# A change to a kernel

A Trainium2 kernel in raw Bass. Each change is traced through the code before it is run; then its result is given, and at the end why.

## The inputs

From the reference program:

~~~python
D_MODEL = 1024
BATCH = 1
SEQ = 256
DEPTH = 1
N_MIXERS = 4
HEAD_DIM = 64
N_Q_HEADS = D_MODEL // HEAD_DIM
N_KV_HEADS = 4
GQA_GROUP = N_Q_HEADS // N_KV_HEADS
ATTN_Q_DIM = N_Q_HEADS * HEAD_DIM
ATTN_KV_DIM = N_KV_HEADS * HEAD_DIM
ATTN_IN_DIM = ATTN_Q_DIM + 2 * ATTN_KV_DIM
SWA_WINDOW = 128
SWA_BLOCK = 128
MOBA_BLOCK = 256
MOBA_TOP_K = 3
MOBA_Q_CHUNK = 64
GLA_HEADS = 4
GLA_KEY_DIM = D_MODEL // (2 * GLA_HEADS)
GLA_VAL_DIM = D_MODEL // GLA_HEADS
GLA_GATE_RANK = 16
GLA_GATE_TEMP = 16.0
GLA_IN_DIM = 2 * GLA_HEADS * GLA_KEY_DIM + 2 * GLA_HEADS * GLA_VAL_DIM + GLA_GATE_RANK
HGRN_EXPAND = 128
HGRN_HEADS = D_MODEL // HGRN_EXPAND
HGRN_KEY_DIM = HGRN_EXPAND
HGRN_VAL_DIM = D_MODEL // HGRN_HEADS
HGRN_IN_DIM = 4 * D_MODEL
LIN_CHUNK = 64
D_FF = ((8 * D_MODEL + 3 * 256 - 1) // (3 * 256)) * 256
RMS_EPS = 1e-6
DEPTH_2 = 2
N_EVEN = (DEPTH_2 + 1) // 2
N_ODD = DEPTH_2 // 2
A_WIDTH = D_MODEL // 2
A_HEADS = 4
A_HEAD_DIM = A_WIDTH // A_HEADS
C_NOPE = 64
def setup_inputs(seed=0):
    out = dict(first_inputs(seed))
    for name, value in second_inputs(seed + 1).items():
        if name != "x":
            out[name + "_2"] = value
    return out
def setup_inputs(seed=0):
    import zlib
    import numpy as np
    out = dict(_drawn_inputs(seed))
    spreads = {}
    factors = {'norm_mix': 3.932,
     'norm_ffn': 3.049,
     'ab_norm_2': 3.131,
     'ab_head_g_2': 8.0,
     'ab_v_g_2': 6.694,
     'ab_bs_2': 6.406,
     'c_norm_2': 8.0,
     'c_q_g_2': 8.0,
     'c_kv_g_2': 8.0,
     'ffn_norm_2': 2.67,
     'final_norm_2': 2.84}
    for name, (base, spread) in spreads.items():
        noise = np.random.default_rng([zlib.crc32(name.encode()), seed]).standard_normal(out[name].shape)
        drawn = base * np.exp(spread * noise) if base else spread * noise
        out[name] = __import__('jax').numpy.asarray(drawn.astype(out[name].dtype))
    for name, factor in factors.items():
        out[name] = (out[name] * factor).astype(out[name].dtype)
    return out
~~~

## The kernel

This version passes the check below. Parts that the changes do not touch are left out, as marked.

~~~python
import math
from contextlib import ExitStack
import concourse.bass as bass
from concourse import mybir
F32 = mybir.dt.float32
F32R = mybir.dt.float32r
I32 = mybir.dt.int32
ALU = mybir.AluOpType
ACT = mybir.ActivationFunctionType
AX = mybir.AxisListType.X
P = 128
SEQ = 256
NT = SEQ // P
DM = 1024
KT = DM // P
EPS = 1e-6
NQH, NKV, HD = 16, 4, 64
SWA_COLS = P + 2 * P
# ... lines 19 to 21 left out
CW = 256
# ... lines 23 to 26 left out
BG = 4
# ... lines 28 to 37 left out
SLOTS = 4
# ... lines 39 to 41 left out
        self.index, self.slot, self.use, self.prev, self.shape = index, slot, use, prev, shape
# ... lines 43 to 46 left out
    at = [0]
    sched = {}
    def add(phase, shape, slot=None):
# ... lines 50 to 73 left out
    at[0] = 0
# ... lines 75 to 99 left out
def build(nc, t_in, out):
# ... lines 101 to 103 left out
    with ctx:
# ... lines 105 to 113 left out
        x_norm = sb("x_norm", [P, NT, DM])
        xT_hi = sb("xT_hi", [P, NT, KT, P], F32R)
        xT_lo = sb("xT_lo", [P, NT, KT, P], F32R)
# ... lines 117 to 119 left out
        ident = sb("ident", [P, P])
        swap = sb("swap", [P, P])
        sel = sb("sel", [AH, AH, P])
        wsT = sb("wsT", [P, BG, P])
        bs_all = sb("bs_all", [P, BG, P])
        dist = sb("dist", [P, SWA_COLS])
# ... lines 126 to 136 left out
        sinks = sb("sinks", [P, NQH])
# ... lines 138 to 148 left out
        def take(parts, *shape):
            n = math.prod(shape)
            a = arena[0:parts, used[0]:used[0] + n]
            used[0] += n
            assert used[0] <= ARENA, used[0]
            if len(shape) == 1:
                return a
            names = "abcd"[:len(shape)]
            return a.rearrange(f"p ({' '.join(names)}) -> p {' '.join(names)}",
                               **{names[i]: shape[i] for i in range(len(shape))})
# ... lines 159 to 162 left out
        prows = take(48, P)
        ws = take(P, BG, P)
# ... lines 165 to 177 stand in the diff
        warm = arena[:, ARENA - P:ARENA]
        assert used[0] <= ARENA - P
# ... lines 180 to 184 left out
        ab_u = take(P, BG, SEQ)
        ab_vb = take(P, NT, BG * P)
# ... lines 187 to 251 left out
        psum = ctx.enter_context(nc.psum_tensor("bank", [P, 8, 512], F32))
        bank = [psum[:, i] for i in range(8)]
        S = {n: ctx.enter_context(nc.semaphore(n)) for n in (
            "hi_done lo_done mm_done acc_done head_loaded head_hi head_lo x0_loaded x1_loaded sinks_loaded small_loaded ws_loaded pos_loaded "
            "gain_loaded cgain_loaded consts_ready dist_step "
            "resid_ready ssq_ready rstd_ready xn_ready t_psum xTh_ready xTl_ready "
            "params_psum params_ready wsT_psum wsT_ready rope_angle rope_ready "
            "act_chain dve_chain pool_chain ab_uh ab_ul ab_r2_ready ab_rc_ready ab_diag_ready ab_R_psum ab_scaled "
            "warm_ready gain_rows_loaded gain_cols_psum gain_cols_ready "
# ... lines 261 to 267 stand in the diff
            "h_sumsq h_rstd hn_ready hT_psum ab_full ab_hi ab_lo pads_ready "
            "c_in0_done c_ssq c_var_ready c_rstd c_cn_ready c_kr4_ready c_csT_ready c_t_psum c_xh c_xl c_cs_psum c_cs_ready "
# ... lines 270 to 292 left out
        xn_order = [(n, t) for n in (0, 1, 3, 2, 4, 5, 6, 7) for t in range(NT)]
        turn = {nt: i + 1 for i, nt in enumerate(norm_order)}
# ... lines 295 to 301 stand in the diff
        def xn_turn(n, t, j):
            return 2 * xn_order.index((n, t)) + 1 + j - 2 * NT
        def quarter(first, second, t, q):
            i = 4 * t + q
            return S[(first, second)[i % 2]], i // 2 + 1
# ... lines 307 to 338 left out
        def _(sp):
            sp.dma_start(x_res[:, 0], t_in["x"][0, 0:P]).then_inc(S["x0_loaded"], 16)
            def small_inputs():
                sp.dma_start(pos_i[:], t_in["positions_2"][0].rearrange("(t p) -> p t", p=P),
                              allow_slow_non_contiguous=True).then_inc(S["pos_loaded"], 16)
                sp.dma_start(sinks[:], t_in["swa_sinks"].broadcast_to([P, NQH])).then_inc(S["sinks_loaded"], 16)
# ... lines 345 to 349 left out
                sp.dma_start(ws[:], t_in["ab_ws_2"][0].rearrange("g t s -> t g s")).then_inc(S["ws_loaded"], 16)
                sp.dma_start(bs_all[:],
                              t_in["ab_bs_2"].broadcast_to([P, BG, P])).then_inc(S["ws_loaded"], 16)
# ... lines 353 to 363 left out
            for i, ch in zip((5, 4, 0, 1, 2, 3), sched["swa_in"]):
                if ch.index == 0:
                    for q, done in enumerate((S["head_loaded"], S["head1_loaded"], S["head2_loaded"], loaded[ch.slot])):
                        k = slice(2 * q, 2 * q + 2)
                        sp.dma_start(view(w_raw, ch)[:, k], cols(w, i * CW, CW)[:, k]).then_inc(done, 16)
# ... lines 369 to 426 left out
            for t in range(NT):
                for j in range(2):
                    sp.wait_ge(S["xn_ready"], xn_turn(7, t, j))
                    sp.dma_start(o[:, t, HALF_D[j]], x_norm[:, t, HALF_D[j]]).then_inc(S["out_stored"], 16)
# ... lines 431 to 434 left out
        def _(pool):
            chain = [0]
            def step(ins):
                chain[0] += 1
                ins.then_inc(S["pool_chain"], 1)
                pool.wait_ge(S["pool_chain"], chain[0])
# ... lines 441 to 443 left out
            def norm(*order):
# ... lines 445 to 464 left out
            pool.tensor_copy(swa_rb, rstd[:].unsqueeze(2).broadcast_to([P, NT, P])).then_inc(S["swa_rb_ready"], 1)
# ... lines 466 to 469 left out
            step(pool.iota(dist[:, 0:P], pattern=[[-1, P]], base=0, channel_multiplier=1,
                           allow_small_or_imprecise_dtypes=True))
            step(pool.iota(dist[:, P:3 * P], pattern=[[-1, 2 * P]], base=P, channel_multiplier=1,
                           allow_small_or_imprecise_dtypes=True))
            for at, sign, op in ((0, -1, ALU.is_ge), (P, 1, ALU.is_gt), (2 * P, -1, ALU.is_ge)):
                d = dist[:, at:at + P]
# ... lines 476 to 481 stand in the diff
            next_gain(1)
# ... lines 483 to 519 left out
            pool.dma_start(c_gain[:, 0:QL], t_in["c_q_g_2"].broadcast_to([P, QL])).then_inc(S["cgain_loaded"], 16)
            pool.dma_start(c_gain[:, QL:QL + KVL], t_in["c_kv_g_2"].broadcast_to([P, KVL])).then_inc(S["cgain_loaded"], 16)
# ... lines 522 to 531 left out
            for n in range(QUADS):
# ... lines 533 to 535 left out
                pool.tensor_copy(c_rdx, c_rden[:, :, 4 * n:4 * n + 4].unsqueeze(3).broadcast_to([P, NT, 4, CV])).then_inc(S["c_rdx_ready"], 1)
            norm((7, 0), (7, 1))
        @block.scalar
        def _(act):
            chain = [0]
            def step(ins):
                chain[0] += 1
                ins.then_inc(S["act_chain"], 1)
                act.wait_ge(S["act_chain"], chain[0])
            act.dma_start(gain_rows[:], t_in["norm_mix"][0].rearrange("(k c) -> k c", c=P)).then_inc(S["gain_rows_loaded"], 16)
            split = [0]
            def high(ch, it=0, stride=0):
# ... lines 548 to 550 left out
                act.activation(view(w_hi, ch), view(w_raw, ch), ACT.Copy).then_inc(S["hi_done"], 1)
# ... lines 552 to 558 left out
            def high_upto(index):
                while split[0] < min(index, n_chunks):
                    high(order[split[0]])
                    split[0] += 1
# ... lines 563 to 578 left out
            def transposed_high(n, t, halves=(0, 1)):
                for half in halves:
                    act.wait_ge(S["t_psum"], 4 * n + 2 * t + half + 1)
                    act.activation(xT_hi[:, t, 4 * half:4 * half + 4, :].rearrange("p k c -> p (k c)"),
                                   bank[2 * t + half][:], ACT.Copy).then_inc(S["xTh_ready"], 1)
            def enter(use, n, early, then):
                sum_squares(n, 0)
                transposed_high(use, 0, (0,))
                sum_squares(n, 1, (0,))
                transposed_high(use, 0, (1,))
                sum_squares(n, 1, (1,))
                high_upto(early)
                transposed_high(use, 1)
                high_upto(then)
# ... lines 593 to 604 left out
            def head_high(ch, at, ready, done):
                act.wait_ge(ready, 16)
                act.activation(view(w_hi, ch)[:, at], view(w_raw, ch)[:, at], ACT.Copy).then_inc(done, 1)
# ... lines 608 to 615 left out
            for half in range(2):
                head_high(c[1], slice(4 * half, 4 * half + 4), loaded[1], S["hi_done"] if half else S["head_hi"])
            split[0] = 2
            high_upto(3)
            sum_squares(0, 0)
            sum_squares(0, 1)
            high_upto(SLOTS)
            act.wait_ge(S["mm_done"], c[0].index + 1)
            act.wait_ge(S["rstd_ready"], NT)
            for t in range(NT):
# ... lines 626 to 666 stand in the diff
                act.wait_ge(S["mm_done"], ch.index + 1 + 3 * it)
                act.activation(ff_act[:], bank[0][:].rearrange("p (a b) -> p a b", a=2),
                               ACT.Silu).then_inc(S["ff1_sg"], 1)
            def hidden_high(i, it=0, buf=0):
                act.wait_ge(S["ff1_h"], i + 1 + it)
                act.activation(ff_hi[buf][:], ff_h[:], ACT.Copy).then_inc(S["ff1_hi"], 1)
            def first_hidden_high(transposed, count, ready):
                act.wait_ge(S[transposed], count)
                act.activation(ff_hi[0][:], bank[2][:].rearrange("p (a b) -> p a b", a=2), ACT.Copy).then_inc(S[ready], 1)
# ... lines 676 to 700 left out
            def plain_high(t):
                for half in range(2):
                    act.wait_ge(S["t_psum"], 4 * 2 + 2 * t + half + 1)
                    act.activation(uT_hi[:, t, 4 * half:4 * half + 4, :].rearrange("p k c -> p (k c)"),
                                   bank[2 * t + half][:], ACT.Copy).then_inc(S["ab_uh"], 1)
            def scaled_high(t, half):
                act.wait_ge(S["ab_scaled"], 2 * t + half + 1)
                act.activation(xT_hi[:, t, 4 * half:4 * half + 4, :].rearrange("p k c -> p (k c)"),
                               bank[2 * t + half][:], ACT.Copy).then_inc(S["xTh_ready"], 1)
# ... lines 710 to 724 left out
            def token_factors():
# ... lines 726 to 751 left out
            act.activation(g_raw, bank[0][0:16, 0:SEQ], ACT.Identity, bias=gate_b[:]).then_inc(S["g_raw_ready"], 1)
# ... lines 753 to 756 left out
            act.wait_ge(S["params_ready"], 1)
# ... lines 758 to 761 left out
            act.activation(g_w, g_w, ACT.Ln, bias=1.0).then_inc(S["g_ln_ready"], 1)
            def pairs(i):
                return bank[AB_BANK[i]][:].rearrange("p (a b) -> p a b", a=2)
            for i in range(4):
                ch = c[5 + i]
                act.wait_ge(S["mm_done"], ch.index + 1)
                act.activation(ab_pad[:, 2 * i:2 * i + 2, 2:2 + SEQ], pairs(5 + i), ACT.Copy).then_inc(S["qk_padded"], 1)
# ... lines 769 to 781 left out
            def decay_weights(h):
                act.wait_ge(S["nM_psum"], h + 1)
                b = bank[h % 2]
                for d, t, src, at in ((0, 0, 0, 0), (0, 1, P, 2 * P), (1, 0, SEQ, 0), (1, 1, SEQ, P)):
                    n = SEQ if (d, t) in ((0, 0), (1, 1)) else P
                    act.activation(ab_e[:, h % 2, d, at:at + n], b[:, src:src + n], ACT.Exp,
                                   bias=ab_t[:, t, d, h:h + 1]).then_inc(S["e_exp"], 1)
            def numerators(h):
                for d in range(2):
                    act.wait_ge(S["num_psum"], 2 * h + d + 1)
                    act.activation(ab_num[:, d, h], bank[4 + d][:, 0:2 * (AD + 1)].rearrange("p (t v) -> p t v", t=NT),
                                   ACT.Copy).then_inc(S["num_ready"], 1)
# ... lines 794 to 901 left out
            def query_tiles(n):
                act.wait_ge(S["c_qn_psum"], n + 1)
                act.activation(c_qn[:, 2 * n:2 * n + 2, :].rearrange("p a b -> p (a b)"), bank[QN_BANK[n]][:],
                               ACT.Copy, scale=-SCALE).then_inc(S["c_qn_ready"], 1)
            def rope_raw(j):
                act.wait_ge(S["mm_done"], sched["c_uq"][2 * j + 1].index + 1)
                act.activation(c_raw[:, j], bank[QR_BANK[j]][:], ACT.Copy).then_inc(S["c_raw_ready"], 1)
            kv, q, o = sched["c_ukv"], sched["c_uq"], sched["c_out"]
# ... lines 910 to 921 left out
            act.activation(c_cs.rearrange("p a b -> p (a b)"), bank[1][:], ACT.Copy, scale=-SCALE).then_inc(S["c_cs_ready"], 1)
# ... lines 923 to 935 left out
            act.activation(c_kr, bank[4][:, 0:SEQ], ACT.Copy).then_inc(S["c_krT_ready"], 1)
# ... lines 937 to 940 left out
            def probabilities(p):
# ... lines 942 to 944 left out
                for e in range(2):
                    h = 2 * p + e
                    for t in range(NT):
                        at = slice(t * SEQ, (t + 1) * SEQ)
                        act.activation(c_p[:, p % 2, e, at], bank[score_bank(p, e)][:, at], ACT.Exp, scale=-1.0,
                                       bias=c_nm[:, p, e, t:t + 1], accum_out=c_sum[:, t, h:h + 1]).then_inc(S["c_probs"], 1)
            def denominators(n):
# ... lines 952 to 954 left out
                act.activation(c_R, bank[1][:], ACT.Copy).then_inc(S["c_R_ready"], 1)
            def output_high(n):
                act.wait_ge(S["c_of_ready"], n + 1)
                act.activation(xT_hi[:, :, 2 * n:2 * n + 2, :], features(c_of), ACT.Copy).then_inc(S["c_oh"], 1)
# ... lines 959 to 979 left out
        def _(dve):
            chain = [0]
            def step(ins):
                chain[0] += 1
                ins.then_inc(S["dve_chain"], 1)
                dve.wait_ge(S["dve_chain"], chain[0])
# ... lines 986 to 998 left out
            def low_upto(index):
                while split[0] < min(index, n_chunks):
                    low(order[split[0]])
                    split[0] += 1
# ... lines 1003 to 1015 left out
            def add_residual(n, t, js=(0, 1)):
                for j in js:
# ... lines 1018 to 1028 left out
                    else:
                        ins = dve.tensor_tensor(x_res[:, t, d], x_res[:, t, d], bank[4 + 2 * t + j][:], ALU.add)
# ... lines 1031 to 1043 stand in the diff
                d = HALF_D[j]
                dve.wait_ge(S["gain_loaded"], 16 * n)
                dve.wait_ge(S["resid_ready"], 4 * additions[n] + 2 * t + j + 1)
                dve.tensor_tensor(x_norm[:, t, d], x_res[:, t, d], gain[:, n % 2, d], ALU.mult).then_inc(S["xn_ready"], 1)
# ... lines 1048 to 1110 left out
            for a in range(2):
                dve.tensor_copy(swap.rearrange("p (j a i) -> p j a i", a=2, i=HALF)[:, :, a],
                                ident.rearrange("p (j a i) -> p j a i", a=2, i=HALF)[:, :, 1 - a]).then_inc(S["swap_ready"], 1)
# ... lines 1114 to 1119 left out
            for half in range(2):
                h = slice(64 * half, 64 * half + 64)
                R = swa_R[h, :].unsqueeze(1).broadcast_to([64, 2, SEQ])
                for dst in range(2):
                    last = dve.tensor_tensor(k_dst[64 * dst:64 * dst + 64, :, half, :], k_ps[h, :, :], R, ALU.mult)
            last.then_inc(S["swa_k_ready"], 1)
            def queries(i):
                dve.wait_ge(S["mm_done"], c[2 + i].index + 1)
                dve.scalar_tensor_tensor(out=swa_qT[:, 2 * i:2 * i + 2, :],
                                         in0=bank[(6, 7, 4, 5)[i]][:].rearrange("p (a b) -> p a b", a=2), scalar=HD ** -0.5,
# ... lines 1130 to 1198 stand in the diff
                dve.wait_ge(S["mm_done"], ch.index + 1 + 3 * it)
# ... lines 1200 to 1202 left out
                dve.tensor_tensor(ff_lo[buf][:], ff_h[:], ff_hi[buf][:].bitcast(F32), ALU.subtract).then_inc(S["ff1_lo"], 1)
            def first_hidden_low(high, count, ready):
# ... lines 1205 to 1211 stand in the diff
                              ALU.mult).then_inc(S["ff1_h"], 1)
            first_hidden_low("ff1_hi", 1, "ff1_lo")
            low_upto(c[4].index + 1)
# ... lines 1215 to 1233 left out
            def both_gained(t, j):
                d = HALF_D[j]
                dve.wait_ge(S["resid_ready"], 4 * additions[2] + 2 * t + j + 1)
                dve.tensor_tensor(x_norm[:, t, d], x_res[:, t, d], both_gains[:, d], ALU.mult).then_inc(S["xn_ready"], 1)
# ... lines 1238 to 1276 left out
            dve.wait_ge(S["params_ready"], 1)
# ... lines 1278 to 1320 left out
            dve.tensor_reduce(ab_ss[:], ab_sq[:], axis=AX, op=ALU.add).then_inc(S["vb_sumsq"], 1)
# ... lines 1322 to 1330 left out
            def full_low(j):
                dve.wait_ge(S["ab_hi"], j + 1)
                k = ab_slot[j]
                dve.tensor_tensor(xT_lo[:, :, k, :], ab_cv[:, j, :].rearrange("p (t c) -> p t c", t=NT),
                                  xT_hi[:, :, k, :].bitcast(F32), ALU.subtract).then_inc(S["ab_lo"], 1)
            weighted_scores(0)
            dve.wait_ge(S["vb_rstd"], 1)
            dve.tensor_tensor(vb, vb, ab_rs.unsqueeze(2).broadcast_to([P, 8, P]), ALU.mult).then_inc(S["vn_ready"], 1)
# ... lines 1339 to 1355 left out
            def sumsq_of_outputs(p):
                hs = slice(2 * p, 2 * p + 2)
# ... lines 1358 to 1378 left out
            def normalised_outputs(p):
                hs = slice(2 * p, 2 * p + 2)
# ... lines 1381 to 1552 left out
            def maxima(p):
                dve.wait_ge(S["c_scores"], p + 1)
                b = score_bank(p, 0)
                dve.tensor_reduce(c_nm[:, p].rearrange("p e t -> p (e t)"), psum[:, b:b + 2].rearrange("p b (t k) -> p (b t) k", t=NT),
                                  axis=AX, op=ALU.min).then_inc(S["c_nmax"], 1)
            def reciprocals(n):
                dve.wait_ge(S["c_probs"], 8 * (n + 1))
                hs = slice(4 * n, 4 * n + 4)
                dve.reciprocal(c_rden[:, :, hs], c_sum[:, :, hs]).then_inc(S["c_rden_ready"], 1)
# ... lines 1562 to 1606 left out
        def _(pe):
# ... lines 1608 to 1613 left out
            def feature_major(ch, dst, between=None):
                hi, lo = view(w_hi, ch), view(w_lo, ch)
                n = ch.shape[1]
                for f in range(max(1, n // P)):
                    w = min(n, P)
                    o = dst[0:w, f * SEQ:(f + 1) * SEQ].rearrange("p (t c) -> p t c", t=NT)
                    if f == 1 and between:
                        between()
                    for k in range(KT):
                        if ch.index == 1 and f == 0 and k == KT // 2:
                            arrived(ch)
                        last = product(o, hi[:, k, f * w:(f + 1) * w], lo[:, k, f * w:(f + 1) * w],
                                       xT_hi[:, :, k, :], xT_lo[:, :, k, :], k == 0, k == KT - 1)
                last.then_inc(S["mm_done"], 1)
            def token_major(ch, dst, kts=KT, k0=0, ts=(0, 1), tile0=None, low_count=None, at=()):
                hi, lo = view(w_hi, ch), view(w_lo, ch)
                for t in ts:
                    for k in range(kts):
                        if low_count and k % 4 == 0:
                            pe.wait_ge(S["xTl_ready"], low_count + k // 4)
                        for kk, action in at:
                            if k == kk:
                                action()
                        last = product(dst[t], xT_hi[:, t, k0 + k, :], xT_lo[:, t, k0 + k, :], hi[:, k, :], lo[:, k, :],
                                       k == 0, k == kts - 1)
                    if t == 0 and tile0:
# ... lines 1640 to 1652 stand in the diff
                            last = product(bank[4 + 2 * t + j][:], stat_hi(t, k), stat_lo(t, k),
                                           hi[:, k, 512 * j:512 * j + 512], lo[:, k, 512 * j:512 * j + 512],
# ... lines 1655 to 1661 stand in the diff
                accumulate(ch, lambda t, k: xT_hi[:, t, 2 * i + k, :], lambda t, k: xT_lo[:, t, 2 * i + k, :], **more)
            def transpose_tile(t, n=None, halves=(0, 1)):
                for half in halves:
                    if n is not None:
                        pe.wait_ge(S["xn_ready"], xn_turn(n, t, half))
                    for k in range(4):
                        kk = 4 * half + k
                        last = pe.transpose(bank[2 * t + half][:, k * P:(k + 1) * P],
                                            x_norm[:, t, kk * P:(kk + 1) * P], ident[:])
                    last.then_inc(S["t_psum"], 1)
            def enter(use, n, visits, before_last=None):
                if n in (0, 3):
                    transpose_tile(0, n)
                if n in DEFERRED:
                    visits[0](0, low_count=4 * use + 1, at=((5, lambda: transpose_tile(1, n, (0,))), (7, lambda: transpose_tile(1, n, (1,)))))
                else:
                    visits[0](0, low_count=4 * use + 1)
                    transpose_tile(1, n)
                for visit in visits[1:]:
                    visit(0)
                for visit in visits:
                    if before_last and visit is visits[-1]:
                        before_last()
                    if visit is visits[0]:
                        visit(1, low_count=4 * use + 3)
                    else:
                        visit(1)
# ... lines 1689 to 1713 left out
            pe.transpose(bank[6][:, 0:KT], gain_rows[:], ident[0:KT, 0:KT]).then_inc(S["gain_cols_psum"], 1)
# ... lines 1715 to 1745 left out
            feature_major(c[1], bank[4])
            def token_factors():
                pe.wait_ge(S["swa_rb_ready"], 1)
# ... lines 1749 to 1843 stand in the diff
                pe.wait_ge(S["ff1_lo"], i + 1 + it)
                accumulate(ch, lambda t, k: ff_hi[buf][:, k, t * P:(t + 1) * P],
                           lambda t, k: ff_lo[buf][:, k, t * P:(t + 1) * P], **more)
            def gate(ch, i, it=0, **more):
                arrived(ch, it, 3)
                pe.wait_ge(S["ff1_sg"], i + it)
                feature_major(ch, bank[0], **more)
            enter(1, 1, [by_tile(c[0], halves(0)), by_tile(c[1], halves(1))])
            gate(c[2], 1, between=hidden_transposes("ff1_h", 1, "ff1_t"))
# ... lines 1853 to 1968 left out
            pe.wait_ge(S["sp_read"], BG)
# ... lines 1970 to 2066 left out
            def feature_tile(dst, hi, lo, tiles, j):
                for k in range(tiles.stop - tiles.start):
                    kk = tiles.start + k
# ... lines 2070 to 2226 left out
~~~

## The check

Each version is built for the chip and then run in the instruction-level simulator with its race detector on. The run must end, and the outputs must be finite and agree with the reference within bounds. A version can fail by a data race, a semaphore race, a deadlock, NaN or inf, wrong values, a read of memory that it has not written, or a refusal by the build. The simulator fills memory that was never written with NaN and refuses most reads of bytes that still belong to an earlier tile.

## Change 1, to the kernel above

~~~diff
--- before.py
+++ after.py
@@ -165,13 +165,13 @@
         swa_qT = take(P, 8, SEQ)
         swa_kT = take(P, NKV, SEQ)
         swa_v = take(P, NT, NKV * HD)
-        swa_s = take(P, 2, 4, SWA_COLS + 2)
+        swa_s = take(P, 3, 4, SWA_COLS + 2)
         SWA_PARTS = ((0, 1 + P), (1 + P, 2 + SWA_COLS))
         swa_pT = take(P, 2, 12, P)
         swa_mx = take(P, NT, NQH)
         swa_nm = take(P, NT, NQH)
         swa_sum = take(P, NT, NQH)
-        swa_rden = take(P, NT, NQH)
+        swa_rden = take(P, NQH, 3)
         swa_rb = take(P, NT, P)
         swa_R = take(P, SEQ)
         WARM = 8
@@ -261,7 +261,7 @@
             "head1_loaded head2_loaded head_t head_xh head_xl swa_rb_ready swa_R_psum swap_ready "
             "ff1_sg ff1_h ff1_t ff1_hi ff1_lo ff2_t ff2_relu ff2_h ff2_hi ff2_lo "
             "swa_q_ready swa_k_ready swa_v_ready swa_scores swa_biased swa_nmax swa_probs swa_pt_psum "
-            "swa_pt_ready swa_o_psum swa_o_ready swa_oT_psum swa_oh_ready swa_ol_ready "
+            "swa_pt_ready swa_sinks_ready swa_normed swa_o_psum swa_oh_ready swa_ol_ready "
             "g_raw_ready g4_loaded g_abs_ready g_ln_ready g_rows_ready g_cols_psum g_cols_ready g_em_ready "
             "qk_padded conv_begun conv_ready qk_ready v1_ready u_ready vb_ready sig_ready "
             "vb_sumsq vb_rstd vn_ready sp_psum sp_read nM_psum e_exp e_ready st_psum w_ready num_psum num_ready "
@@ -295,7 +295,7 @@
         DEFERRED = (4, 6)
         UNSCALED = (2, 3, 4, 5, 6)
         rstd_turn = {nt: i + 1 for i, nt in enumerate(nt for nt in norm_order if nt[0] not in UNSCALED)}
-        SWA_PT_BANK = ((2, 2, 2), (2, 2, 2), (2, 2, 2), (2, 0, 1))
+        SWA_PT_BANK = ((2, 3, 2), (2, 3, 2), (2, 3, 2), (2, 0, 1))
         HALF_D = (slice(0, DM // 2), slice(DM // 2, DM))
         def half_turn(n, t, j):
             return 2 * turn[n, t] - 1 + j
@@ -476,6 +476,12 @@
                 ins = pool.affine_select(out=d, in_=d, compare_op=op, fill=BIG, base=0,
                                          pattern=[[sign, P]], channel_multiplier=-sign)
                 ins.then_inc(S["dist_step"], 1)
+            pool.wait_ge(S["sinks_loaded"], 16)
+            for g in range(4):
+                if g == 3:
+                    pool.wait_ge(S["swa_probs"], 8)
+                pool.tensor_copy(swa_s[:, g % 3, :, 0:SWA_COLS + 2:SWA_COLS + 1],
+                                 sinks[:, 4 * g:4 * g + 4].unsqueeze(2).broadcast_to([P, 4, 2])).then_inc(S["swa_sinks_ready"], 1)
             pool.wait_ge(S["gain_loaded"], 16)
             load_gain(2)
             norm((1, 0), (1, 1))
@@ -626,41 +632,55 @@
                 last = act.activation(swa_v[:, t], bank[5][:, t * CW:(t + 1) * CW], ACT.Copy, scale=rstd[:, t:t + 1])
             last.then_inc(S["swa_v_ready"], 1)
             high_upto(c[1].index + 1 + SLOTS)
-            def swa_probabilities(g):
-                act.wait_ge(S["swa_nmax"], g + 1)
-                for j in range(4):
+            def swa_probabilities(g, half):
+                if half == 0:
+                    act.wait_ge(S["swa_nmax"], g + 1)
+                for j in (2 * half, 2 * half + 1):
                     h = 4 * g + j
                     for t, (a, b) in enumerate(SWA_PARTS):
-                        s = swa_s[:, g % 2, j, a:b]
-                        act.activation(s, s, ACT.Exp, bias=swa_nm[:, t, h:h + 1],
+                        p = swa_s[:, g % 3, j, a:b]
+                        act.activation(p, p, ACT.Exp, bias=swa_nm[:, t, h:h + 1],
                                        accum_out=swa_sum[:, t, h:h + 1]).then_inc(S["swa_probs"], 1)
-            def swa_transposed(g):
-                for u in range(3):
-                    act.wait_ge(S["swa_pt_psum"], 3 * g + u + 1)
-                    act.activation(swa_pT[:, g % 2, 4 * u:4 * u + 4, :].rearrange("p a b -> p (a b)"),
-                                   bank[SWA_PT_BANK[g][u]][:], ACT.Copy).then_inc(S["swa_pt_ready"], 1)
-                    if u == 1 and g >= 1:
-                        swa_operand(g - 1)
+            def swa_transposed(g, u):
+                act.wait_ge(S["swa_pt_psum"], 3 * g + u + 1)
+                if u == 0 and g >= 2:
+                    act.wait_ge(S["swa_o_psum"], g - 1)
+                act.activation(swa_pT[:, g % 2, 4 * u:4 * u + 4, :].rearrange("p a b -> p (a b)"),
+                               bank[SWA_PT_BANK[g][u]][:], ACT.Copy).then_inc(S["swa_pt_ready"], 1)
             def swa_operand(g):
-                act.wait_ge(S["swa_oT_psum"], g + 1)
-                act.activation(xT_hi[:, :, 2 * g:2 * g + 2, :], bank[3][:].rearrange("p (t k c) -> p t k c", t=NT, k=2),
+                act.wait_ge(S["swa_o_psum"], g + 1)
+                act.activation(xT_hi[:, :, 2 * g:2 * g + 2, :], bank[3][:].rearrange("p (k t c) -> p t k c", t=NT, k=2),
                                ACT.Copy).then_inc(S["swa_oh_ready"], 1)
             o = sched["swa_out"]
-            high_upto(c[2].index + 1 + SLOTS)
-            swa_probabilities(0)
-            swa_transposed(0)
-            high_upto(c[3].index + 1 + SLOTS)
-            swa_probabilities(1)
-            high_upto(c[4].index + 1 + SLOTS)
-            swa_transposed(1)
-            high_upto(c[5].index + 1 + SLOTS)
-            swa_probabilities(2)
-            swa_transposed(2)
+            high_upto(o[1].index + 1)
+            swa_probabilities(0, 0)
+            swa_probabilities(0, 1)
+            swa_transposed(0, 0)
+            swa_probabilities(1, 0)
+            swa_transposed(0, 1)
+            swa_transposed(0, 2)
+            swa_probabilities(1, 1)
+            swa_operand(0)
+            swa_transposed(1, 0)
+            high_upto(o[2].index + 1)
+            swa_transposed(1, 1)
+            swa_transposed(1, 2)
+            swa_probabilities(2, 0)
+            high_upto(o[3].index + 1)
+            swa_operand(1)
+            swa_transposed(2, 0)
+            swa_probabilities(2, 1)
+            swa_probabilities(3, 0)
+            swa_probabilities(3, 1)
+            swa_transposed(2, 1)
+            swa_transposed(2, 2)
+            swa_transposed(3, 0)
+            swa_operand(2)
+            swa_transposed(3, 1)
+            swa_transposed(3, 2)
             high_upto(o[0].index + 1 + SLOTS)
-            swa_probabilities(3)
-            swa_transposed(3)
+            swa_operand(3)
             high_upto(o[1].index + 1 + SLOTS)
-            swa_operand(3)
             c = sched["ffn1"]
             enter(1, 1, 0, c[3].index + 1)
             def silu_gate(ch, i, it=0):
@@ -1031,13 +1051,13 @@
                     ins.then_inc(S["resid_ready"], 1)
             def enter(use, n, early, then):
                 add_residual(n, 0)
+                low_upto(early)
                 normalise(n, 0, x_norm)
                 add_residual(n, 1, (0,))
                 transposed_low(use, 0, (0,))
                 add_residual(n, 1, (1,))
                 transposed_low(use, 0, (1,))
                 normalise(n, 1, x_norm)
-                low_upto(early)
                 transposed_low(use, 1)
                 low_upto(then)
             def gained(n, t, j):
@@ -1130,69 +1150,77 @@
                                          in1=swa_R.unsqueeze(1).broadcast_to([P, 2, SEQ]),
                                          op0=ALU.mult, op1=ALU.mult).then_inc(S["swa_q_ready"], 1)
             queries(0)
-            low_upto(c[0].index + 1 + SLOTS)
             dve.wait_ge(S["params_psum"], 1)
             dve.tensor_copy(pcols[:], bank[0][:, 0:48]).then_inc(S["params_ready"], 1)
             dve.wait_ge(S["wsT_psum"], 1)
-            dve.tensor_copy(wsT[:], bank[1][:].rearrange("p (a b) -> p a b", a=BG)).then_inc(S["wsT_ready"], 1)
-            low_upto(c[1].index + 1 + SLOTS)
+            dve.tensor_copy(wsT[:], bank[3][:].rearrange("p (a b) -> p a b", a=BG)).then_inc(S["wsT_ready"], 1)
+            low_upto(c[0].index + 1 + SLOTS)
             dve.wait_ge(S["dist_step"], 3)
-            dve.wait_ge(S["sinks_loaded"], 16)
-            def swa_bias(g):
+            def swa_bias(g, half):
+                if g == 3 and half == 0:
+                    dve.wait_ge(S["swa_pt_psum"], 3)
+                dve.wait_ge(S["swa_scores"], 2 * g + half + 1)
+                for e in range(2):
+                    j = 2 * half + e
+                    slope = 2.0 ** (-8.0 * (4 * g + j + 1) / NQH)
+                    dve.scalar_tensor_tensor(out=swa_s[:, g % 3, j, 1:1 + SWA_COLS], in0=dist[:], scalar=-slope,
+                                             in1=bank[e][:, 0:SWA_COLS], op0=ALU.mult,
+                                             op1=ALU.add).then_inc(S["swa_biased"], 1)
+            def swa_maxima(g):
                 hs = slice(4 * g, 4 * g + 4)
-                if g >= 2:
-                    dve.wait_ge(S["swa_pt_psum"], 3 * (g - 1))
-                for at in (0, SWA_COLS + 1):
-                    last = dve.tensor_copy(swa_s[:, g % 2, :, at:at + 1], sinks[:, hs].unsqueeze(2))
-                for j in range(4):
-                    h = 4 * g + j
-                    dve.wait_ge(S["swa_scores"], h + 1)
-                    slope = 2.0 ** (-8.0 * (h + 1) / NQH)
-                    dve.scalar_tensor_tensor(out=swa_s[:, g % 2, j, 1:1 + SWA_COLS], in0=dist[:], scalar=-slope,
-                                             in1=bank[h % 2][:, 0:SWA_COLS], op0=ALU.mult,
-                                             op1=ALU.add).then_inc(S["swa_biased"], 1)
-                    if j == 2 and g >= 2:
-                        swa_operand(g - 2)
                 dve.wait_ge(S["swa_biased"], 4 * g + 4)
+                dve.wait_ge(S["swa_sinks_ready"], g + 1)
                 for t, (a, b) in enumerate(SWA_PARTS):
-                    last = dve.tensor_reduce(swa_mx[:, t, hs], swa_s[:, g % 2, :, a:b], axis=AX, op=ALU.max)
+                    last = dve.tensor_reduce(swa_mx[:, t, hs], swa_s[:, g % 3, :, a:b], axis=AX, op=ALU.max)
                 step(last)
                 dve.tensor_scalar(swa_nm[:, :, hs], swa_mx[:, :, hs], -1.0, None, ALU.mult).then_inc(S["swa_nmax"], 1)
-            def swa_output(g):
-                hs = slice(4 * g, 4 * g + 4)
-                dve.wait_ge(S["swa_probs"], 8 * (g + 1))
-                step(dve.reciprocal(swa_rden[:, :, hs], swa_sum[:, :, hs]))
-                dve.wait_ge(S["swa_o_psum"], g + 1)
-                for t in range(NT):
-                    r = swa_rden[:, t, hs].unsqueeze(2).broadcast_to([P, 4, HD])
-                    dve.tensor_tensor(x_norm[:, t, 256 * g:256 * g + 256].rearrange("p (h d) -> p h d", d=HD),
-                                      bank[3][:, 256 * t:256 * t + 256].rearrange("p (h d) -> p h d", d=HD), r,
-                                      ALU.mult).then_inc(S["swa_o_ready"], 1)
+            def swa_normalised(g, half):
+                h = 4 * g + 2 * half
+                dve.wait_ge(S["swa_probs"], 8 * g + 4 * half + 4)
+                dve.reciprocal(swa_rden[:, h:h + 2, 0:2], swa_sum[:, :, h:h + 2].rearrange("p t h -> p h t"))
+                step(dve.reciprocal(swa_rden[:, h:h + 2, 2:3], swa_sum[:, 1, h:h + 2].unsqueeze(2)))
+                p = swa_s[:, g % 3, 2 * half:2 * half + 2, 1:1 + SWA_COLS].rearrange("p j (b k) -> p j b k", b=3)
+                dve.tensor_tensor(p, p, swa_rden[:, h:h + 2, :].unsqueeze(3).broadcast_to([P, 2, 3, P]),
+                                  ALU.mult).then_inc(S["swa_normed"], 1)
             def swa_operand(g):
                 dve.wait_ge(S["swa_oh_ready"], g + 1)
                 k = slice(2 * g, 2 * g + 2)
-                dve.tensor_tensor(xT_lo[:, :, k, :], bank[3][:].rearrange("p (t k c) -> p t k c", t=NT, k=2),
+                dve.tensor_tensor(xT_lo[:, :, k, :], bank[3][:].rearrange("p (k t c) -> p t k c", t=NT, k=2),
                                   xT_hi[:, :, k, :].bitcast(F32), ALU.subtract).then_inc(S["swa_ol_ready"], 1)
             o = sched["swa_out"]
-            swa_bias(0)
+            swa_bias(0, 0)
             queries(1)
-            low_upto(c[2].index + 1 + SLOTS)
-            swa_bias(1)
+            swa_bias(0, 1)
+            swa_maxima(0)
+            low_upto(c[1].index + 1 + SLOTS)
+            swa_bias(1, 0)
+            swa_normalised(0, 0)
+            swa_normalised(0, 1)
+            swa_bias(1, 1)
             queries(2)
-            low_upto(c[3].index + 1 + SLOTS)
+            swa_maxima(1)
+            swa_bias(2, 0)
+            low_upto(o[0].index + 1)
+            swa_normalised(1, 0)
+            swa_bias(2, 1)
             queries(3)
-            swa_output(0)
-            swa_bias(2)
-            low_upto(c[4].index + 1 + SLOTS)
-            swa_output(1)
-            swa_bias(3)
-            low_upto(c[5].index + 1 + SLOTS)
-            swa_output(2)
+            swa_normalised(1, 1)
+            swa_operand(0)
+            swa_bias(3, 0)
+            swa_maxima(2)
+            low_upto(o[1].index + 1)
+            swa_normalised(2, 0)
+            swa_bias(3, 1)
+            swa_operand(1)
+            swa_maxima(3)
+            swa_normalised(2, 1)
+            swa_normalised(3, 0)
+            swa_normalised(3, 1)
+            low_upto(o[2].index + 1)
+            swa_operand(2)
+            low_upto(o[3].index + 1)
+            swa_operand(3)
             low_upto(o[0].index + 1 + SLOTS)
-            swa_operand(2)
-            swa_output(3)
-            swa_operand(3)
-            low_upto(o[1].index + 1 + SLOTS)
             c = sched["ffn1"]
             def hidden(ch, i, it=0, buf=0):
                 dve.wait_ge(S["ff1_sg"], i + 1 + it)
@@ -1205,7 +1233,7 @@
                 dve.wait_ge(S[high], count)
                 dve.tensor_tensor(ff_lo[0][:], bank[2][:].rearrange("p (a b) -> p a b", a=2),
                                   ff_hi[0][:].bitcast(F32), ALU.subtract).then_inc(S[ready], 1)
-            enter(1, 1, 0, c[3].index + 1)
+            enter(1, 1, c[1].index + 1, c[3].index + 1)
             dve.wait_ge(S["ff1_sg"], 1)
             dve.wait_ge(S["mm_done"], c[1].index + 1)
             dve.tensor_tensor(ff_h[:], ff_act[:], bank[1][:].rearrange("p (a b) -> p a b", a=2),
@@ -1640,13 +1668,10 @@
                         last.then_inc(S[tile0], 1)
                     if t == NT - 1:
                         last.then_inc(S["mm_done"], 1)
-            def accumulate(ch, stat_hi, stat_lo, first=False, end=False, ts=(0, 1), phase_end=False, norm=None,
-                           before=()):
+            def accumulate(ch, stat_hi, stat_lo, first=False, end=False, ts=(0, 1), js=(0, 1), phase_end=False, norm=None):
                 hi, lo = view(w_hi, ch), view(w_lo, ch)
                 for t in ts:
-                    for j in range(2):
-                        if before and before[0] == (t, j):
-                            before[1]()
+                    for j in js:
                         if norm and (t, j) == ((1, 0) if norm in UNSCALED else (1, 1)):
                             transpose_tile(0, norm)
                         for k in range(2):
@@ -1655,7 +1680,7 @@
                                            first and k == 0, end and k == 1)
                         if phase_end and (t, j) != (1, 1):
                             last.then_inc(S["acc_done"], 1)
-                    if t == NT - 1:
+                    if (t, j) == (1, 1):
                         last.then_inc(S["mm_done"], 1)
             def operand_out(ch, i, **more):
                 arrived(ch)
@@ -1749,95 +1774,116 @@
                 for t in range(NT):
                     last = pe.transpose(bank[2][:, t * P:(t + 1) * P], swa_rb[:, t, :], ident[:])
                 last.then_inc(S["swa_R_psum"], 1)
-            def swa_queries(i):
+            def swa_queries(i, between):
                 arrived(c[2 + i])
                 if i == 2:
                     pe.wait_ge(S["swa_k_ready"], 1)
                 if i == 3:
                     pe.wait_ge(S["swa_v_ready"], 1)
-                feature_major(c[2 + i], bank[(6, 7, 4, 5)[i]], between=token_factors if i == 0 else None)
-            swa_queries(0)
+                feature_major(c[2 + i], bank[(6, 7, 4, 5)[i]], between=between)
+            swa_queries(0, token_factors)
             pe.wait_ge(S["consts_ready"], 2)
             pe.wait_ge(S["small_loaded"], 64)
             pe.transpose(bank[0][:, 0:48], prows, ident[0:48, 0:48]).then_inc(S["params_psum"], 1)
             pe.wait_ge(S["ws_loaded"], 32)
             for g in range(BG):
-                last = pe.transpose(bank[1][:, g * P:(g + 1) * P], ws[:, g, :], ident[:])
+                last = pe.transpose(bank[3][:, g * P:(g + 1) * P], ws[:, g, :], ident[:])
             last.then_inc(S["wsT_psum"], 1)
-            swa_queries(1)
-            pe.wait_ge(S["params_ready"], 1)
-            pe.wait_ge(S["wsT_ready"], 1)
-            def swa_scores(h):
-                pe.wait_ge(S["swa_q_ready"], h // 4 + 1)
-                if h >= 2:
-                    pe.wait_ge(S["swa_biased"], h - 1)
-                at = slice(64 * (h % 2), 64 * (h % 2) + 64)
-                b = bank[h % 2]
-                kv = h // (NQH // NKV)
-                pe.matmul(b[:, 0:P], swa_qT[at, h // 2, 0:P], swa_kT[at, kv, 0:P], start=True, stop=True)
-                pe.matmul(b[:, P:SWA_COLS], swa_qT[at, h // 2, P:SEQ], swa_kT[at, kv, :],
-                          start=True, stop=True).then_inc(S["swa_scores"], 1)
+            def swa_scores(g, half):
+                n = 2 * g + half
+                pe.wait_ge(S["swa_q_ready"], g + 1)
+                if n == 0:
+                    pe.wait_ge(S["swa_k_ready"], 1)
+                    pe.wait_ge(S["params_ready"], 1)
+                else:
+                    pe.wait_ge(S["swa_biased"], 2 * n)
+                for qs, ks, cs in ((slice(0, P), slice(0, P), slice(0, P)), (slice(P, SEQ), slice(0, SEQ), slice(P, SWA_COLS))):
+                    for e in range(2):
+                        at = slice(64 * e, 64 * e + 64)
+                        last = pe.matmul(bank[e][:, cs], swa_qT[at, n, qs], swa_kT[at, g, ks], start=True, stop=True)
+                last.then_inc(S["swa_scores"], 1)
             def swa_transposes(g, u):
                 n = 3 * g + u
-                if u == 0:
-                    pe.wait_ge(S["swa_probs"], 8 * (g + 1))
-                if n >= 1 and SWA_PT_BANK[g][u] == 2:
-                    pe.wait_ge(S["swa_pt_ready"], n)
-                for b in range(4):
-                    j, part = (4 * u + b) // 3, (4 * u + b) % 3
-                    last = pe.transpose(bank[SWA_PT_BANK[g][u]][:, b * P:(b + 1) * P],
-                                        swa_s[:, g % 2, j, 1 + part * P:1 + (part + 1) * P], ident[:])
+                pe.wait_ge(S["swa_normed"], 2 * g + (1 if u == 0 else 2))
+                b = SWA_PT_BANK[g][u]
+                if b == 2 and n:
+                    pe.wait_ge(S["swa_pt_ready"], n - (u == 2))
+                if b == 3:
+                    if g == 0:
+                        pe.wait_ge(S["wsT_ready"], 1)
+                    else:
+                        pe.wait_ge(S["swa_ol_ready"], g)
+                if b < 2:
+                    pe.wait_ge(S["swa_biased"], NQH)
+                for i in range(4):
+                    j, part = (4 * u + i) // 3, (4 * u + i) % 3
+                    last = pe.transpose(bank[b][:, i * P:(i + 1) * P], swa_s[:, g % 3, j, 1 + part * P:1 + (part + 1) * P], ident[:])
                 last.then_inc(S["swa_pt_psum"], 1)
-            def scores_and_transposes(g):
-                for j in range(4):
-                    if g + 1 < 4:
-                        swa_scores(4 * (g + 1) + j)
-                    if j == 2 and g >= 1:
-                        swa_operand(g - 1)
-                    if 0 <= g and j < 3:
-                        swa_transposes(g, j)
             def swa_values(g):
                 pe.wait_ge(S["swa_pt_ready"], 3 * (g + 1))
-                if g >= 1:
+                pe.wait_ge(S["swa_v_ready"], 1)
+                if g:
                     pe.wait_ge(S["swa_ol_ready"], g)
                 v = [swa_v[:, t, g * HD:(g + 1) * HD] for t in range(NT)]
                 pt = swa_pT[:, g % 2]
-                for j in range(4):
-                    o = [bank[3][:, CW * t + j * HD:CW * t + (j + 1) * HD] for t in range(NT)]
-                    pe.matmul(o[0], pt[:, 3 * j, :], v[0], start=True, stop=True)
-                    pe.matmul(o[1], pt[:, 3 * j + 1, :], v[0], start=True, stop=False)
-                    last = pe.matmul(o[1], pt[:, 3 * j + 2, :], v[1], start=False, stop=True)
+                for m in range(2):
+                    for part in range(2):
+                        for e in range(2):
+                            j = 2 * m + e
+                            out = bank[3][64 * e:64 * e + 64, m * SEQ:(m + 1) * SEQ]
+                            if part == 0:
+                                pe.matmul(out, v[0], pt[:, 3 * j:3 * j + 2, :].rearrange("p a b -> p (a b)"), start=True, stop=False)
+                            else:
+                                last = pe.matmul(out[:, P:SEQ], v[1], pt[:, 3 * j + 2, :], start=False, stop=True)
                 last.then_inc(S["swa_o_psum"], 1)
-            def swa_operand(g):
-                pe.wait_ge(S["swa_o_ready"], 2 * (g + 1))
-                for t in range(NT):
-                    for k in range(2):
-                        at = (2 * t + k) * P
-                        kk = 2 * g + k
-                        last = pe.transpose(bank[3][:, at:at + P], x_norm[:, t, kk * P:(kk + 1) * P], ident[:])
-                last.then_inc(S["swa_oT_psum"], 1)
             o = sched["swa_out"]
-            pe.wait_ge(S["swa_k_ready"], 1)
-            scores_and_transposes(-1)
-            swa_queries(2)
-            scores_and_transposes(0)
-            swa_queries(3)
-            pe.wait_ge(S["swa_v_ready"], 1)
+            def out_part(i, t, j, **more):
+                pe.wait_ge(S["swa_ol_ready"], i + 1)
+                if i == 0:
+                    pe.wait_ge(S["swa_q_ready"], 4)
+                operand_out(o[i], i, ts=(t,), js=(j,), first=i == 0, end=i == 3, phase_end=i == 3, **more)
+            def turns_and_scores():
+                swa_transposes(0, 1)
+                swa_scores(2, 0)
+                swa_transposes(0, 2)
+            swa_queries(1, lambda: swa_scores(0, 0))
+            swa_scores(0, 1)
+            swa_queries(2, lambda: swa_scores(1, 0))
+            swa_scores(1, 1)
+            swa_transposes(0, 0)
+            swa_queries(3, turns_and_scores)
+            swa_scores(2, 1)
             swa_values(0)
-            scores_and_transposes(1)
-            pe.wait_ge(S["swa_q_ready"], 4)
+            swa_transposes(1, 0)
+            swa_scores(3, 0)
+            swa_transposes(1, 1)
+            swa_transposes(1, 2)
+            out_part(0, 0, 0)
+            out_part(0, 0, 1)
+            swa_scores(3, 1)
             swa_values(1)
-            operand_out(o[0], 0, first=True)
-            scores_and_transposes(2)
+            swa_transposes(2, 0)
+            out_part(0, 1, 0)
+            out_part(0, 1, 1)
+            out_part(1, 0, 0)
+            out_part(1, 0, 1)
+            swa_transposes(2, 1)
+            swa_transposes(2, 2)
+            out_part(1, 1, 0)
+            swa_transposes(3, 0)
+            swa_transposes(3, 1)
             swa_values(2)
-            operand_out(o[1], 1, before=((1, 1), lambda: scores_and_transposes(3)))
+            swa_transposes(3, 2)
+            out_part(1, 1, 1)
+            out_part(2, 0, 0)
             swa_values(3)
-            pe.wait_ge(S["swa_ol_ready"], 3)
-            operand_out(o[2], 2, ts=(0,), before=((0, 1), lambda: swa_operand(3)))
-            pe.wait_ge(S["swa_ol_ready"], 4)
-            operand_out(o[3], 3, ts=(0,), end=True, phase_end=True)
-            operand_out(o[2], 2, ts=(1,))
-            operand_out(o[3], 3, ts=(1,), end=True, phase_end=True, norm=1)
+            out_part(2, 0, 1)
+            out_part(2, 1, 0)
+            out_part(3, 0, 0)
+            out_part(3, 0, 1)
+            out_part(2, 1, 1)
+            out_part(3, 1, 0)
+            out_part(3, 1, 1, norm=1)
             c = sched["ffn1"]
             def down(ch, i, it=0, buf=0, **more):
                 arrived(ch, it, 3)
~~~

### Trace

1. Hunks, in order.
 - `swa_s` goes from two slots to three. `swa_rden` becomes `[P, NQH, 3]`.
 - Semaphores: `swa_sinks_ready` and `swa_normed` come in; `swa_o_ready` and `swa_oT_psum` go.
 - `SWA_PT_BANK` uses bank 3 for u = 1 of groups 0 to 2.
 - Pool writes the sink columns 0 and 385 of `swa_s`.
 - ACT: half-group exponentials, single copies to `swa_pT`, `swa_operand` in (k t c) layout, new order.
 - DVE `enter`: `low_upto(early)` moves ahead of `normalise(n, 0)`.
 - DVE: wsT is read from bank 3; bias by halves, `swa_maxima`, `swa_normalised` in place, new order.
 - The ffn1 `enter` gets `early = c[1].index + 1`.
 - PE: `accumulate` gains `js` and loses `before`. Scores, transposes, values and out parts are rewritten.

2. Space. `swa_s` grows by 4·386 = 1544 elements and `swa_rden` by 16, so 1560 elements or 6240 bytes. The printed takes from `prows` on sum to 12584 elements. `ARENA` and lines 159 to 162 are left out, so the assert cannot be evaluated.

3. Sinks. `0:386:385` gives columns 0 and 385, shape [P,4,2], matching the broadcast. For g = 3, slot 0 is rewritten after `swa_probs` 8, when group 0's eight exponentials have used the sinks. Normalising and transposing touch only 1..384. `swa_maxima` waits `swa_sinks_ready` g+1, and ACT follows through `swa_nmax`. Closed.

4. Slot 0 at `swa_bias(3, 0)`: does a transpose of group 0 still read it? The wait `swa_pt_psum` 3 covers all three. Closed.

5. Scores. n = 2g+half; head 4g+2·half+e sits in `swa_qT[64e.., n]` and its bias uses j = 2·half+e. Before n, `swa_biased` 2n means every earlier read of banks 0 and 1 is done. The row tiles e = 0 and 1 write different banks, as the Trainium skill's PSUM page asks for row tiles. The n = 0 case waits `params_ready` for bank 0; wsT has left bank 1.

6. Normalising. Block 0 is tile 0; blocks 1 and 2 are tile 1. `swa_rden[..., 0:2]` takes both sums as (h, t) and `2:3` takes the t = 1 sum. The step on the second reciprocal covers the first: the Trainium skill's TensorE page calls DVE a strict FIFO, and the semaphore supplies the visibility that DRAIN alone does not. Probabilities needed: 8g+4·half+4, four per half. Transpose u = 0 uses j 0,0,0,1, all half 0, so `swa_normed` 2g+1 is enough; u = 1 reaches j = 2 and waits 2g+2.

7. Bank 2. u = 0 waits `swa_pt_ready` n, all earlier copies. u = 2 waits n−1 = 3g+1, the copy of (g,0), its previous user. Group 3 u = 0 waits 9, covering (2,2).

8. Bank 3. (0,1) waits `wsT_ready`; (1,1) waits `swa_ol_ready` 1, (2,1) waits 2. `swa_values(g)` waits `swa_pt_ready` 3(g+1) and `swa_ol_ready` g. In `swa_operand` DVE reads the bank only after `swa_oh_ready`, so ACT and DVE are apart there. Group 3 puts u = 1, 2 in banks 0 and 1 after `swa_biased` 16. `swa_pT[g%2]` is overwritten after `swa_o_psum` g−1, which is values(g−2). Closed.

9. Values. Output is [64, 256] at partitions 64e, with v as stationary of 64 columns and pt blocks 3j, 3j+1 moving; part 1 adds v[1] to columns 128..255. Does a start flag wipe an open sum? e = 0 and e = 1 lie in different quadrants, so their flags are independent. m = 1 clears bits only after m = 0 has finished. Columns 0..127 never get a stop, but by the PSUM page that flag changes nothing on the chip. Partition 64e+d and columns (k t c) match `xT_hi[:, :, 2g:2g+2]`. Each operand has at most three free dimensions.

10. `xT_hi` still holds x while the queries run. `swa_operand(0)` on ACT waits `swa_o_psum` 1, issued after `swa_queries(3)`; matmuls complete in program order. DVE follows ACT. Closed.

11. Deadlock, first trips. Chunks 0..5 are inputs, 6..9 outputs. ACT's `high_upto(8)` needs about `mm_done` 4 if slots rotate by four (the slot lines are left out). PE reaches 4 through `swa_queries(1)`, whose scores need `params_ready` and `swa_q_ready` 1, both ahead on DVE. DVE bias(0,0), queries(1), bias(0,1), maxima(0), low 5 and bias(1,0) need scores 1 to 3, which PE gives without probabilities. Normalised(0,0) and (0,1) need probs 8; ACT does both before its first transposed copy.

12. Middle. PE inside queries(3): transposes(0,1) needs normed 2, scores(2,0) needs q_ready 3 and biased 8, transposes(0,2) needs pt_ready 1. All are met. DVE operand(0) needs values(0), which needs pt_ready 3 from ACT, after probs(1,0) with nmax 2. DVE maxima(1) precedes. bias(3,0) needs scores 7, issued after values(0) and transposes(1,0), whose normed 3 is ahead on DVE. PE out_part(0) needs low 7 and q_ready 4, both earlier on DVE. scores(3,1) waits biased 14, which bias(3,0) gives.

13. Last trips. ACT transposed(2,0) needs normed 5; DVE normalised(2,0) needs probs 20, given earlier. nmax 4 comes after bias(3,1) and operand(1), with oh 2 earlier on ACT. transposes(3,0) needs pt_ready 9 and normed 7, both reachable. values(3) needs pt_ready 12 and ol 3; DVE operand(2) needs values(2). High 11 needs about `mm_done` 7 and high 12 needs 8, both issued before values(3) finishes the phase. No cycle.

14. Accumulation. Each bank sees i = 0, 1, 2, 3 in order: bank 7 gets (0),(1),(2),(3) with (2,1,1) ahead of (3,1,1). `mm_done` rises in index order at each (1,1). `acc_done` comes in the order (0,0), (0,1), (1,0). `norm=1` transposes tile 0 before (1,1), when all tile 0 readers of `xT_hi` are issued; banks 0 and 1 were copied by pt_ready 12. Other callers keep `js=(0, 1)` and the same increments. Whether a left-out caller passes `before=` cannot be seen.

15. `enter` on DVE. Can low 12 wait for a high that needs `normalise(1, 0)`? ACT does `high_upto(o[1].index + 1 + SLOTS)` = 12 before its `enter`, so no. In its `enter`, ACT splits `early` after `transposed_high(use, 0, ...)`, which needs tile 0's x_norm. If a left-out DVE call passes an `early` whose highs come only there, a cycle would form. Whether the left-out lines hold such a call cannot be seen.

16. Weighing. No fault is met in the printed lines. The riskiest new access is `swa_values` into bank 3 beside the shared transposes, closed by the `swa_pt_ready` 3(g+1) and `swa_ol_ready` g waits. What remains is unseen: the arena size and any other `enter` calls. A pass is the likelier result.

Verdict before the run: it passes the check (chance of passing: 77 in 100).

### Result

The version passed the check. It also gave the right result on a Trainium2 chip.

## Why change 1 passed

A near version deadlocked:

~~~text
DeadlockException: Deadlock detected!
simulate(): machine quiescent with 25 timeline(s) still parked — deadlock:
  core 0 I-1594: parked on SemWait { wait: SyncWait { sync_type: semaphore, id: 122, ant_name: Some("xTh_ready"), wait_mode: sem_ge_imm, wait_value: Some(7), wait_reg: None }, receive_overhead_ns: 7 }
  core 0 I-3054: parked on SemWait { wait: SyncWait { sync_type: semaphore, id: 101, ant_name: Some("lo_done"), wait_mode: sem_ge_imm, wait_value: Some(11), wait_reg: None }, receive_overhead_ns: 12 }
[cut]
~~~

From that version to this one:

~~~diff
--- before.py
+++ after.py
@@ -679,5 +679,7 @@
             swa_transposed(3, 1)
             swa_transposed(3, 2)
+            high_upto(o[0].index + 1 + SLOTS)
             swa_operand(3)
+            high_upto(o[1].index + 1 + SLOTS)
             c = sched["ffn1"]
             enter(1, 1, 0, c[3].index + 1)
@@ -1050,4 +1052,5 @@
             def enter(use, n, early, then):
                 add_residual(n, 0)
+                low_upto(early)
                 normalise(n, 0, x_norm)
                 add_residual(n, 1, (0,))
@@ -1056,5 +1059,4 @@
                 transposed_low(use, 0, (1,))
                 normalise(n, 1, x_norm)
-                low_upto(early)
                 transposed_low(use, 1)
                 low_upto(then)
@@ -1219,4 +1221,5 @@
             low_upto(o[3].index + 1)
             swa_operand(3)
+            low_upto(o[0].index + 1 + SLOTS)
             c = sched["ffn1"]
             def hidden(ch, i, it=0, buf=0):
@@ -1231,5 +1234,5 @@
                 dve.tensor_tensor(ff_lo[0][:], bank[2][:].rearrange("p (a b) -> p a b", a=2),
                                   ff_hi[0][:].bitcast(F32), ALU.subtract).then_inc(S[ready], 1)
-            enter(1, 1, 0, c[3].index + 1)
+            enter(1, 1, c[1].index + 1, c[3].index + 1)
             dve.wait_ge(S["ff1_sg"], 1)
             dve.wait_ge(S["mm_done"], c[1].index + 1)
~~~

The weak point is the entry into ffn1. On PE, `enter` runs `visits[0](0, low_count=4 * use + 1)` on the split weights of `c[0]` before `transpose_tile(1, n)`. With six input and four output chunks, `c[0].index` is 10, so its low half is `lo_done` 11.

In the near version DVE had no `low_upto(o[0].index + 1 + SLOTS)`, and `early` was 0. Low 11 therefore lay only in `low_upto(then)`, after `transposed_low(use, 1)`. The message fits: one instruction is parked on `xTh_ready` 7 = 4·1 + 2·1 + 0 + 1, the other on `lo_done` 11. Likely these are DVE and PE. ACT produces `xTh_ready` 7 only after `t_psum` 7, which comes from PE's tile 1 transposes, behind the blocked visit.

Here `low_upto(o[0].index + 1 + SLOTS)` (6 + 1 + 4 = 11) runs before DVE's `enter`. ACT supplies highs 11 and 12 before its own. Low 12 follows through `early = c[1].index + 1`, now ahead of `normalise(n, 0, x_norm)`. Which of these edits suffices alone was not run.

The rule comes from the code: weights used before the tile 1 transposes must be split before either engine waits for those transposes. The message confirms it.

The trace in hindsight. The forecast was right. Step 15 came closest: it found that ACT reaches 12 before its `enter`. It asked only whether DVE could starve for a high. It never stated that PE needs `lo_done` 11 before the tile 1 transposes, which step 13's "No cycle" also skipped. Step 11 is false in one item: "maxima(0), low 5 and bias(1,0)"; the call there is `low_upto(c[1].index + 1 + SLOTS)`, 1 + 1 + 4 = 6, and low 5 comes before `swa_bias(0, 0)`. Steps 2, 14 and 15 left open the arena size, callers passing `before=` and any other `enter` calls. The pass settles that none of them fails the check. Step 11's slot rotation rested on left-out lines.

To carry over. When weight splits are reordered around a phase entry, trace the first matmul visit on PE: the high and low splits it waits for must be issued before ACT and DVE wait for transposes that PE issues after that visit.
